# A change to a kernel

A Trainium2 kernel in raw Bass. Each change is traced through the code before it is run; then its result is given, and at the end why.

## The inputs

From the reference program:

~~~python
D_MODEL = 1024
BATCH = 1
SEQ = 1024
DEPTH = 1
CHUNK = 64
HEAD_DIM = 64
SB_HEADS = D_MODEL // 4 // HEAD_DIM
SB_WIDTH = SB_HEADS * HEAD_DIM
SB_BLOCK = 128
LRU_WIDTH = D_MODEL // 2
LRU_BLOCKS = 8
LRU_BLOCK_DIM = LRU_WIDTH // LRU_BLOCKS
LRU_C = 8.0
CONV_WIDTH = 4
SWA_HEADS = D_MODEL // 4 // HEAD_DIM
SWA_KV_HEADS = 2
SWA_GROUP = SWA_HEADS // SWA_KV_HEADS
SWA_WIDTH = SWA_HEADS * HEAD_DIM
SWA_KV_WIDTH = SWA_KV_HEADS * HEAD_DIM
WINDOW = 128
WINDOW_CHUNKS = WINDOW // CHUNK
REL_BUCKETS = 32
REL_MAX_DIST = 128
D_MIX = SB_WIDTH + LRU_WIDTH + SWA_WIDTH
D_IN = 3 * SB_WIDTH + 2 * LRU_WIDTH + SWA_WIDTH + 2 * SWA_KV_WIDTH
D_FF = 4 * D_MODEL
EPS = 1e-6
NEG_INF = -1e30
kernel_name = "hymba_style_sb_rglru_swa_encoder"
_drawn_inputs = setup_inputs
def setup_inputs(seed: int = 0) -> dict:
    key = jax.random.key(seed)
    ks = jax.random.split(key, 20)
    f32 = jnp.float32
    L = DEPTH
    def nrm(k, shape, scale):
        return jax.random.normal(k, shape, f32) * scale
    def gain(k, shape):
        return 1.0 + 0.05 * jax.random.normal(k, shape, f32)
    a0 = jax.random.uniform(ks[10], (L, LRU_WIDTH), f32, 0.9, 0.999)
    return {
        "x": jax.random.normal(ks[0], (BATCH, SEQ, D_MODEL), f32),
        "g_pre_mix": gain(ks[1], (L, D_MODEL)),
        "w_in": nrm(ks[2], (L, D_MODEL, D_IN), D_MODEL ** -0.5),
        "conv_w": nrm(ks[3], (L, CONV_WIDTH, LRU_WIDTH), CONV_WIDTH ** -0.5),
        "conv_b": nrm(ks[4], (L, LRU_WIDTH), 0.01),
        "lru_wa": nrm(ks[5], (L, LRU_BLOCKS, LRU_BLOCK_DIM, LRU_BLOCK_DIM), LRU_BLOCK_DIM ** -0.5),
        "lru_ba": nrm(ks[6], (L, LRU_WIDTH), 0.01),
        "lru_wx": nrm(ks[7], (L, LRU_BLOCKS, LRU_BLOCK_DIM, LRU_BLOCK_DIM), LRU_BLOCK_DIM ** -0.5),
        "lru_bx": nrm(ks[8], (L, LRU_WIDTH), 0.01),
        "lru_lambda": jnp.log(a0) - jnp.log1p(-a0),
        "swa_sinks": nrm(ks[9], (L, SWA_HEADS), 0.5),
        "rel_bias": nrm(ks[11], (REL_BUCKETS, SWA_HEADS), 0.5),
        "g_group": gain(ks[12], (L, D_MIX)),
        "w_out": nrm(ks[13], (L, D_MIX, D_MODEL), D_MIX ** -0.5),
        "g_post_mix": gain(ks[14], (L, D_MODEL)),
        "g_pre_mlp": gain(ks[15], (L, D_MODEL)),
        "w_ff_in": nrm(ks[16], (L, D_MODEL, D_FF), D_MODEL ** -0.5),
        "w_ff_out": nrm(ks[17], (L, D_FF, D_MODEL), D_FF ** -0.5),
        "g_post_mlp": gain(ks[18], (L, D_MODEL)),
    }
def setup_inputs(seed=0):
    import zlib
    import numpy as np
    out = dict(_drawn_inputs(seed))
    spreads = {}
    factors = {'lru_ba': 41.591, 'lru_bx': 29.392, 'swa_sinks': 200.0}
    for name, (base, spread) in spreads.items():
        noise = np.random.default_rng([zlib.crc32(name.encode()), seed]).standard_normal(out[name].shape)
        drawn = base * np.exp(spread * noise) if base else spread * noise
        out[name] = __import__('jax').numpy.asarray(drawn.astype(out[name].dtype))
    for name, factor in factors.items():
        out[name] = (out[name] * factor).astype(out[name].dtype)
    return out
~~~

## The kernel

This version passes the check below. Parts that the changes do not touch are left out, as marked.

~~~python
# ... lines 1 to 3 stand in the diff
import concourse.bass as bass
from concourse import mybir
F32 = mybir.dt.float32
F32R = mybir.dt.float32r
U32 = mybir.dt.uint32
ALU = mybir.AluOpType
ACT = mybir.ActivationFunctionType
AX_X = mybir.AxisListType.X
P = 128
BANK = 512
S = 1024
D = 1024
HEAD = 64
CHUNK = 64
# ... lines 18 to 23 left out
CONV_WIDTH = 4
# ... lines 25 to 27 left out
TOK = S // P
KD = D // P
HALVES = S // BANK
GRANULE = 256
IN_COLS = [768, 1024, 1280, 1536, 0, 256, 1792, 2048, 512]
N_IN = len(IN_COLS)
# ... lines 34 to 40 left out
FRESH = (P1, P2, P5)
A_SLOTS, B_SLOTS = 3, 4
COLUMNS = {"g_pre_mix": KD, "g_pre_mlp": KD, "g_group": KD, "conv_w": CONV_WIDTH * LRU_TILES,
# ... lines 44 to 61 stand in the diff
        ACT_AT, W_AT, STAGE_AT, Y_AT, X_AT, WORK_AT, CONST_AT = (
            base, base + 64 * K, base + 96 * K, base + 104 * K, base + 136 * K,
            base + 176 * K, base + 200 * K)
# ... lines 65 to 67 left out
        def const(name, width):
            t = at(name, [P, width], cursor[0])
            cursor[0] += (4 * width + 31) // 32 * 32
            return t
        def sem(name):
            return ctx.enter_context(nc.semaphore(name))
        act_hi = at("act_hi", [P, KD, S], ACT_AT, F32R)
        act_lo = at("act_lo", [P, KD, S], ACT_AT + 32 * K, F32R)
# ... lines 76 to 116 left out
        work = at("work", [P, 6, S], WORK_AT)
        ident = const("ident", P)
        ones = const("ones", 1)
        rs_row = const("rs_row", S)
        bias_band = const("bias_band", 2 * P)
        columns_c = const("columns_c", sum(COLUMNS.values()))
        first = [sum(list(COLUMNS.values())[:i]) for i in range(len(COLUMNS))]
        g_pre_mix_c, g_pre_mlp_c, g_group_c, conv_w_c, conv_b_c, ba_c, bx_c, lam_c = (
            columns_c[:, at:at + width] for at, width in zip(first, COLUMNS.values()))
        norm_x, eps_row = conv_w_c[:, 0:TOK], conv_w_c[:, TOK:2 * TOK]
        lru_cols = const("lru_cols", 3 * LRU_TILES)
# ... lines 128 to 134 stand in the diff
        var_b = const("var_b", TOK)
        var = const("var", 3 * TOK)
        ln_var = const("ln_var", 3 * TOK)
        rs0 = const("rs0", 3 * TOK)
        rs_t = const("rs_t", 3 * TOK)
        rstd = const("rstd", 3 * TOK)
        m_row = const("m_row", 4 * TOK)
        sink_e = const("sink_e", 4 * TOK)
# ... lines 143 to 152 stand in the diff
        win_p = (work[:, 4, :], work[:, 5, :], work[:, 1, :], work[:, 0, :])
        win_bank = (4, 6, 4, 6)
        x_loaded = [sem(f"x_loaded{i}") for i in range(4)]
        xt_loaded = [sem(f"xt_loaded{i}") for i in range(len(XT_PARTS))]
        columns_loaded, rel_loaded, sinks_loaded = (
            sem("columns_loaded"), sem("rel_loaded"), sem("sinks_loaded"))
        stage_loaded = [sem(f"stage_loaded{i}") for i in range(2)]
        window_w_loaded = sem("window_w_loaded")
        w_hi_ready, w_lo_ready = sem("w_hi_ready"), sem("w_lo_ready")
# ... lines 162 to 178 stand in the diff
        conv_ready, gates_ready, gate_sig = (
            sem("conv_ready"), sem("gates_ready"), sem("gate_sig"))
        gelu_poly, gelu_sig, gelu_used = sem("gelu_poly"), sem("gelu_sig"), sem("gelu_used")
# ... lines 182 to 288 left out
        def slot_free(eng, g):
            if 2 <= g < N_IN + 2:
                eng.wait_ge(proj_ready, 4 * (g - 1))
# ... lines 292 to 314 left out
        SQUARE_BANKS = ((0, 3), (1, 3), (0, 1))
# ... lines 316 to 364 left out
        def _(sp):
# ... lines 366 to 390 left out
            def load_turned(i):
                half, k0, k1 = XT_PARTS[i]
                toks = slice(BANK * half, BANK * (half + 1))
                sp.dma_start(xt[:, k0:k1, toks], x_turned[half, k0:k1]
                             .rearrange("k p n -> p k n"))\
                    .then_inc(xt_loaded[i], 16)
            def load_quarter(q):
                s, odd = divmod(q, 2)
                sp.dma_start(stage[:, s, BANK * odd:BANK * (odd + 1)]
                             .rearrange("p (k n) -> p k n", k=2),
                             w_first[q])\
                    .then_inc(stage_loaded[s] if odd else quarter_loaded[s], 16)
            load_quarter(0)
            load_turned(0)
            load_turned(1)
# ... lines 406 to 430 stand in the diff
                    sp.dma_start(gate_w[r:r + HEAD, blk // 2, col:col + HEAD], w[0, blk])\
                        .then_inc(gate_w_loaded, 16)
            for g in range(3, N_IN):
                load_in(g, w_in[0], IN_COLS[g])
            for n in range(2):
                load_out(N_IN + n, w_out[0], (2 * P, 4 * P), 512 * n)
            load_out_by_group(N_IN + 2, w_out[0], 0)
            load_out_by_group(N_IN + 3, w_out[0], 512)
# ... lines 439 to 443 left out
            sp.dma_start(rs_row[:, :], g_post_mix.partition_broadcast(P)).then_inc(rows_loaded, 16)
# ... lines 445 to 449 left out
            def block_of(s, i, j):
                at_chunk = CHUNK_FF * (s // 2)
                if s % 2:
                    rows, cols = at_chunk + BANK * i, BANK * j
                    w = w_ff_out[0]
                else:
                    rows, cols = BANK * i, at_chunk + BANK * j
# ... lines 457 to 471 left out
            sp.dma_start(rs_row[:, :], g_post_mlp.partition_broadcast(P)).then_inc(rows_loaded, 16)
# ... lines 473 to 495 left out
        def _(pool):
            n = [0]
            def after(ins):
                n[0] += 1
                ins.then_inc(pool_step, 1)
                pool.wait_ge(pool_step, n[0])
            after(nc.gpsimd.memset(ident[:, :], 0.0))
            nc.gpsimd.affine_select(out=ident[:, :], in_=ident[:, :], compare_op=ALU.not_equal,
                                    fill=1.0, base=0, pattern=[[-1, P]],
# ... lines 505 to 516 stand in the diff
                pool.wait_ge(proj_copied, tile_copied(2 + c // 2, c % 2))
                if c:
                    pool.wait_ge(gelu_used, c)
                after(nc.gpsimd.tensor_tensor(poly, g, g, ALU.mult))
                after(nc.gpsimd.tensor_scalar(poly, poly, 0.044715, 1.0, ALU.mult, ALU.add))
                nc.gpsimd.tensor_tensor(poly, poly, g, ALU.mult).then_inc(gelu_poly, 1)
            def sum_squares(grp, tiles):
                pool.wait_ge(grp_sq, sum(len(x) for x in GROUPS[:grp + 1]))
                while len(tiles) > 1:
                    for a, b in zip(tiles[0::2], tiles[1::2]):
                        ins = nc.gpsimd.tensor_tensor(a, a, b, ALU.add)
                        if len(tiles) > 2:
                            after(ins)
                    tiles = tiles[0::2]
                ins.then_inc(sq_summed, 1)
# ... lines 532 to 534 left out
            nc.gpsimd.affine_select(out=sb_mask[:, S - P:S], in_=sb_mask[:, S - P:S],
                                    compare_op=ALU.is_ge, fill=0.0, base=0, pattern=[[1, P]],
                                    channel_multiplier=-1).then_inc(tables_ready, 1)
            def keep_before(n):
                own = sb_w[:, n % 4, keys(n) - P:keys(n)]
                pool.wait_ge(beta_ready, n + 1)
                nc.gpsimd.affine_select(out=own, in_=own, compare_op=ALU.is_gt, fill=0.0,
                                        base=0, pattern=[[-1, P]], channel_multiplier=1)\
# ... lines 543 to 559 left out
        def _(pe):
# ... lines 561 to 567 left out
            def first_granule(half):
                whi, wlo = w_slot(w_hi, 0, "in"), w_slot(w_lo, 0, "in")
                toks = slice(BANK * half, BANK * (half + 1))
                def one_pass(k, w, act, first=False, last=False):
                    for n in range(2):
                        mm = nc.tensor.matmul(ps[:, proj_bank(0, n, half), :],
                                              w[:, k, P * n:P * (n + 1)], act[:, k, toks],
                                              start=first, stop=last, skip_group_check=True)
                        if last:
                            mm.then_inc(proj_ready, 1)
# ... lines 578 to 587 left out
            def feature_major(g, n, half, between={}):
                whi, wlo = w_slot(w_hi, g % 2, "in"), w_slot(w_lo, g % 2, "in")
                for k in range(KD):
                    cols = slice(P * n, P * (n + 1))
                    toks = slice(BANK * half, BANK * (half + 1))
                    mm = three_passes(ps[:, proj_bank(g, n, half), :],
                                      (whi[:, k, cols], wlo[:, k, cols]),
                                      (act_hi[:, k, toks], act_lo[:, k, toks]),
                                      k == 0, k == KD - 1)
                    if k in between:
                        between[k]()
                mm.then_inc(proj_ready, 1)
            def token_values(pair, between={}):
                whi, wlo = w_slot(w_hi, 0, "in"), w_slot(w_lo, 0, "in")
                bank = proj_bank(N_IN - 1, pair % 2, pair // 2)
                for i in range(2):
                    toks = slice(P * (2 * pair + i), P * (2 * pair + i + 1))
                    for k in range(KD):
                        mm = three_passes(ps[:, bank, GRANULE * i:GRANULE * (i + 1)],
                                          (act_hi[:, k, toks], act_lo[:, k, toks]),
                                          (whi[:, k, :], wlo[:, k, :]), k == 0, k == KD - 1, True)
# ... lines 609 to 621 stand in the diff
                    toks = slice(P * s, P * (s + 1))
                    mm = three_passes(ps[:, bank, :],
                                      (a_hi[:, k, toks], a_lo[:, k, toks]),
                                      (whi[:, k, :], wlo[:, k, :]), k == first, k == last)
                return mm
            pe.wait_ge(warm_ready, 1)
            for i in range(WARM_UP):
# ... lines 629 to 641 stand in the diff
                    for r in range(2):
                        rows = slice(HEAD * r, HEAD * (r + 1))
                        mm = nc.tensor.matmul(ps[:, 4 + 2 * r + half, :], gate_w[rows, c, :],
                                              work[rows, 0, BANK * half:BANK * (half + 1)],
                                              start=True, stop=True)
                mm.then_inc(gates_ready, 1)
            def square_turns(grp, squares):
                pe.wait_ge(sq_summed, grp + 1)
                for i in range(TOK):
                    mm = nc.tensor.transpose(ps[:, SQUARE_BANKS[grp][i // 4], P * (i % 4):P * (i % 4 + 1)],
                                             squares[:, P * i:P * (i + 1)], ident[:, :])
                mm.then_inc(grp_sum, 1)
            def turn_cv():
                pe.wait_ge(win_max, 4)
                for i in range(TOK):
                    mm = nc.tensor.transpose(ps[:, 6 + i // 4, P * (i % 4):P * (i % 4 + 1)],
                                             cv_t[:, P * i:P * (i + 1)], ident[:, :])
                mm.then_inc(cv_turned, 1)
            def window_scores(part):
                if part == 0:
                    pe.wait_ge(proj_copied, 4 * (C_KV + 1))
# ... lines 663 to 665 left out
                for i in range(TOK):
                    c = TOK * part + i
                    lo = max(0, CHUNK * (c - 1))
                    off = P - min(P, CHUNK * (c + 1) - lo)
                    for kv in range(2):
                        rows = slice(HEAD * kv, HEAD * (kv + 1))
                        mm = nc.tensor.matmul(
                            ps[:, win_bank[2 * part + kv] + i // 4,
                               P * (i % 4) + off:P * (i % 4 + 1)],
                            cq_t[rows, P * c:P * (c + 1)],
                            ck_t[rows, lo:CHUNK * (c + 1)], start=True, stop=True)
# ... lines 677 to 713 stand in the diff
                            window_scores(0)
                        if f == 4 * N_IN - 3:
                            pe.wait_ge(proj_copied, 4 * N_IN - 3)
                            square_turns(0, work[:, 0, :])
                            window_scores(1)
            def turn(i, c, n_blocks):
                for b in range(n_blocks):
                    mm = nc.tensor.transpose(ps[:, piece_bank(i), P * b:P * (b + 1)],
                                             c[:, P * b:P * (b + 1)], ident[:, :])
                mm.then_inc(turned_ready, 1)
# ... lines 724 to 734 left out
            def window_out(part, half):
# ... lines 736 to 742 left out
                for j in range(4):
# ... lines 744 to 746 left out
                    for kv in range(2):
                        rows = slice(HEAD * kv, HEAD * (kv + 1))
                        mm = nc.tensor.matmul(ps[rows, 6, P * j:P * (j + 1)], v[:, i, rows],
                                              turned_slot(2 * part + kv)[:, at_chunk],
                                              start=True, stop=True)
                mm.then_inc(win_out, 1)
            def scores(u):
                p, t = UNITS[u]
                if u == 0:
                    pe.wait_ge(proj_copied, 4 * N_IN)
# ... lines 757 to 761 left out
                for c in range(pieces(2 * u)):
                    cols = slice(BANK * c, min(BANK * (c + 1), keys(2 * u)))
                    for a in range(2):
                        rows = slice(HEAD * a, HEAD * (a + 1))
                        mm = nc.tensor.matmul(ps[:, 2 * a + c, 0:cols.stop - cols.start],
                                              sq_t[p][rows, P * t:P * (t + 1)],
                                              sk_t[p][rows, cols], start=True, stop=True)
                mm.then_inc(z_ready, 1)
# ... lines 770 to 776 left out
            def weighted(u):
                p, t = UNITS[u]
                if u == 0:
                    pe.wait_ge(proj_copied, 4 * N_IN)
# ... lines 781 to 785 left out
                for j in range(t + 1):
                    for a in range(2):
                        mm = nc.tensor.matmul(
# ... lines 789 to 792 left out
                mm.then_inc(pv_done, 1)
            def recurrent_out(n, ks=range(OUT_K)):
# ... lines 795 to 809 left out
                if ks[-1] == OUT_K - 1:
                    mm.then_inc(y_ready, 1)
# ... lines 812 to 843 left out
            def turn_hidden_inputs(ts):
                for t in ts:
# ... lines 846 to 857 left out
                    mm.then_inc(xt_ready, 1)
            for e, (s, g) in enumerate(OUT_ORDER):
# ... lines 860 to 864 left out
                for i, k in enumerate((2, 0)):
# ... lines 866 to 869 left out
                    token_major((N_IN + g) % 2, hi, lo, s, (k, k + 1), bank_out(n + i),
                                first=k, last=k + 1).then_inc(y_ready, 1)
# ... lines 872 to 886 left out
            def product(s, i):
                n = PRODUCTS * s + i
                last = n == N_PRODUCTS - 1
                for kk in range(2):
# ... lines 891 to 899 left out
                    for k in range(2):
                        for t in range(4):
# ... lines 902 to 907 left out
                            mm = half_product(s, n, kk, k, t, i in FRESH)
                            if kk == 1 and k == 1 and t % 2:
                                mm.then_inc(product_done, 1)
                    if kk == 0:
                        mm.then_inc(half_done, 1)
                if last:
                    for t in range(4):
                        for kk in range(2):
                            for k in range(2):
                                mm = half_product(s, n, kk, k, t, i in FRESH)
                        mm.then_inc(product_done, 1)
# ... lines 919 to 923 left out
            for i, bank in BY_TENSOR.items():
# ... lines 925 to 927 left out
                for c in range(2):
                    mm = nc.tensor.matmul(ps[:, bank + c, :], rstd_diag[:, i, :],
                                          out_gained[i // 2][:, i % 2, BANK * c:BANK * (c + 1)],
                                          start=False, stop=True, skip_group_check=True)
                mm.then_inc(sums_in_banks, 1)
        @block.scalar
        def _(act):
            n_step = [0]
            def after(ins):
                n_step[0] += 1
                ins.then_inc(act_step, 1)
                act.wait_ge(act_step, n_step[0])
# ... lines 940 to 951 left out
            def squares(i, junk, rows=None):
# ... lines 953 to 955 left out
                nc.scalar.activation(junk, y[:, i, :] if rows is None else rows, ACT.Square,
                                     accum_out=sumsq[:, i:i + 1]).then_inc(sumsq_ready, 1)
            def first_rsqrt(cols, used):
                act.wait_ge(sumsq_ready, n_squares[0])
                if used:
                    act.wait_ge(rs0_ready, used)
                    act.wait_ge(rstd_ready, used)
                after(nc.scalar.activation(ln_var[:, cols], sumsq[:, cols], ACT.Ln,
# ... lines 964 to 975 stand in the diff
                after(nc.scalar.activation(ln_var[:, cols], var[:, cols], ACT.Ln))
                nc.scalar.activation(rs0[:, cols], ln_var[:, cols], ACT.Exp, scale=-0.5)\
                    .then_inc(grp_rs0, 1)
# ... lines 979 to 985 left out
            def round_quarter(q):
                s, odd = divmod(q, 2)
                act.wait_ge(stage_loaded[s] if odd else quarter_loaded[s], 16)
                nc.scalar.copy(w_hi[:, 0, BANK * q:BANK * (q + 1)],
                               stage[:, s, BANK * odd:BANK * (odd + 1)])\
                    .then_inc(w_hi_ready if odd else quarter_hi, 1)
            act.dma_start(columns_c[:, :], columns).then_inc(columns_loaded, 16)
# ... lines 993 to 995 left out
            round_inputs(1)
            for q in range(1, 4):
                round_quarter(q)
# ... lines 999 to 1006 stand in the diff
            after(nc.scalar.activation(lam_t[:, :], lam_t[:, :], ACT.Exp))
            nc.scalar.activation(lam_t[:, :], lam_t[:, :], ACT.Ln, bias=1.0).then_inc(lam_ln, 1)
            act.wait_ge(eps_ready, 1)
            for i in range(TOK):
                if i % 2 == 0:
# ... lines 1012 to 1018 stand in the diff
                if c:
                    act.wait_ge(lru_done, c)
                    nc.scalar.activation(xr[:, c - 1, :], o_t[2 + c - 1], ACT.Square)\
                        .then_inc(grp_sq, 1)
                act.wait_ge(gates_ready, c + 1)
                for r in range(2):
                    rows = slice(HEAD * r, HEAD * (r + 1))
# ... lines 1026 to 1032 stand in the diff
                    other = slice(HEAD * (1 - r), HEAD * (2 - r))
                    nc.scalar.activation(cc[rows, :], ps[other, 4 + 2 * r:6 + 2 * r, :],
                                         ACT.Sigmoid, bias=bx_c[rows, c:c + 1])\
# ... lines 1036 to 1044 left out
                act.wait_ge(one_minus, c + 1)
                nc.scalar.activation(dd, dd, ACT.Sqrt).then_inc(root_ready, 1)
            def round_recurrent(k):
# ... lines 1048 to 1060 stand in the diff
                if g == N_IN - 2:
                    act.wait_ge(sq_folded, 2)
                    round_recurrent(1)
                    round_recurrent(2)
                if g == N_IN - 1:
                    nc.scalar.preload_act_table_set("natural_log_exp_and_others")
                    act.wait_ge(lru_done, LRU_TILES)
                    nc.scalar.activation(work[:, 0, :], o_t[5], ACT.Square).then_inc(grp_sq, 1)
# ... lines 1069 to 1073 left out
            def window_value_copies():
                act.wait_ge(cv_turned, 1)
                act.wait_ge(proj_ready, 4 * N_IN)
                for b in range(2):
                    nc.scalar.copy(cvtok[:, 4 * b:4 * b + 4, :], ps[:, 6 + b, :]).then_inc(cv_copied, 1)
            def window_exp(h):
                act.wait_ge(win_max, h + 1)
                for i in range(TOK):
                    own = win_p[h][:, P * i:P * (i + 1)]
                    ins = nc.scalar.activation(own, own, ACT.Exp,
                                               bias=m_row[:, TOK * h + i:TOK * h + i + 1],
                                               accum_out=den[:, TOK * h + i:TOK * h + i + 1])
                ins.then_inc(win_exp, 1)
# ... lines 1087 to 1089 left out
            def recurrent_row(n):
# ... lines 1091 to 1095 left out
                nc.scalar.activation(dst, ps[:, bank_out(n), :], ACT.Copy,
                                     scale=rstd[:, s:s + 1]).then_inc(row_copied, 1)
# ... lines 1098 to 1199 left out
            for n in range(2):
                nc.scalar.activation(work[:, 4 + n, :], o_t[n], ACT.Square).then_inc(grp_sq, 1)
# ... lines 1202 to 1260 left out
            def round_a(n, kk):
# ... lines 1262 to 1265 left out
                nc.scalar.copy(a_slot(half)[:, 0], src).then_inc(a_hi_ready, 1)
            def round_b(n, kk):
# ... lines 1268 to 1271 left out
                nc.scalar.copy(b_slot(half)[:, 0], src).then_inc(b_hi_ready, 1)
# ... lines 1273 to 1276 left out
            def evict(n):
# ... lines 1278 to 1288 left out
                for pair in range(2):
# ... lines 1290 to 1301 left out
                    else:
                        nc.scalar.copy(dst, ps[:, b:b + 2, :]).then_inc(act_evicted, 1)
# ... lines 1304 to 1408 left out
            act.wait_ge(rstd_ready, N_ROOTS + 1)
            for j in BY_TENSOR:
                nc.scalar.activation(rstd_diag[:, j, :], ident[:, :], ACT.Copy,
                                     scale=rstd[:, j:j + 1]).then_inc(diag_ready, 1)
# ... lines 1413 to 1419 left out
        def _(dve):
            n_step = [0]
            def after(ins):
                n_step[0] += 1
                ins.then_inc(dve_step, 1)
                dve.wait_ge(dve_step, n_step[0])
# ... lines 1426 to 1441 left out
            def rsqrt(cols, ready):
# ... lines 1443 to 1445 left out
                newton(cols).then_inc(rstd_ready, 1)
                dve.wait_ge(rstd_ready, ready)
            def turned_variance(grp):
                cols = slice(TOK * grp, TOK * (grp + 1))
                dve.wait_ge(grp_sum, grp + 1)
                for half, bank in enumerate(SQUARE_BANKS[grp]):
                    first = TOK * grp + 4 * half
                    ins = nc.vector.tensor_reduce(
# ... lines 1454 to 1492 left out
            after(nc.vector.tensor_scalar(decay_c[:, :], lam_c[:, :], -1.0, 0.0, ALU.mult, ALU.max))
            dve.wait_ge(lam_ln, 1)
            after(nc.vector.tensor_tensor(decay_c[:, :], decay_c[:, :], lam_t[:, :], ALU.add))
            after(nc.vector.tensor_scalar(neg_decay_c[:, :], decay_c[:, :], -LRU_C, None, ALU.mult))
# ... lines 1497 to 1509 stand in the diff
                ins = nc.vector.tensor_scalar(a, r, tap(CONV_WIDTH - 1), conv_b_c[:, c:c + 1],
                                              ALU.mult, ALU.add)
                for lag in range(1, CONV_WIDTH):
                    after(ins)
                    ins = nc.vector.scalar_tensor_tensor(
                        out=a[:, lag:], in0=r[:, 0:S - lag], scalar=tap(CONV_WIDTH - 1 - lag),
                        in1=a[:, lag:], op0=ALU.mult, op1=ALU.add)
                ins.then_inc(conv_ready, 1)
            def recurrent_input(c):
                a, b, cc, dd, e = (work[:, 0, :], xr[:, c, :], work[:, 1, :], work[:, 2, :],
                                   work[:, 3, :])
                dve.wait_ge(gate_sig, 4 * c + 4)
                after(nc.vector.tensor_tensor(cc, cc, a, ALU.mult))
# ... lines 1523 to 1543 left out
            def copy_scaled(g, half, n):
                dve.wait_ge(proj_ready, 4 * g + 2 * half + n + 1)
                toks = slice(BANK * half, BANK * (half + 1))
                src = ps[:, proj_bank(g, n, half), :]
                if g == N_IN - 1:
                    for i in range(2):
                        s = 2 * (2 * half + n) + i
                        ins = nc.vector.tensor_scalar(
                            vtok[:, s, :], src[:, GRANULE * i:GRANULE * (i + 1)],
                            norm_x[:, s:s + 1], None, ALU.mult)
                    ins.then_inc(proj_copied, 1)
                    return
                scale = SCALE if g in (4, CQ) else 1.0
                if g != CQ:
                    ins = nc.vector.scalar_tensor_tensor(
                        out=proj_tile(g, n)[:, toks], in0=src, scalar=scale, in1=rs_row[:, toks],
                        op0=ALU.mult, op1=ALU.mult)
                else:
                    own = cq_t[HEAD * n:HEAD * (n + 1), S * half:S * (half + 1)]\
                        .rearrange("p (c a q) -> p a c q", a=2, q=CHUNK)
                    for a in range(2):
                        rows = slice(HEAD * a, HEAD * (a + 1))
                        ins = nc.vector.scalar_tensor_tensor(
# ... lines 1567 to 1570 left out
                ins.then_inc(proj_copied, 1)
# ... lines 1572 to 1579 left out
            def shift_v():
                dve.wait_ge(cv_copied, 2)
                nc.vector.memset(cvshift[0:CHUNK, 0, :], 0.0).then_inc(cv_shifted, 1)
                nc.vector.tensor_copy(cvshift[0:CHUNK, 1:TOK, :], cvtok[CHUNK:P, 0:TOK - 1, :])\
                    .then_inc(cv_shifted, 1)
                nc.vector.tensor_copy(cvshift[CHUNK:P, :, :], cvtok[0:CHUNK, :, :])\
                    .then_inc(cv_shifted, 1)
            def window_max(h):
# ... lines 1588 to 1593 left out
                elif h == 3:
                    dve.wait_ge(grp_sum, 1)
                band = bias_band[:, P * (h % 2):P * (h % 2 + 1)].unsqueeze(1)
# ... lines 1597 to 1603 stand in the diff
                    nc.vector.tensor_tensor(s[:, 0, CHUNK:P], scores[:, 0, CHUNK:P],
                                            band[:, 0, CHUNK:P], ALU.add)
                after(nc.vector.tensor_tensor(s[:, first:, :], scores[:, first:, :],
                                              band.to_broadcast([P, TOK - first, P]), ALU.add))
                after(nc.vector.tensor_reduce(m, s, AX_X, ALU.max))
                nc.vector.tensor_scalar(m, m, sink_c[:, h % 2:h % 2 + 1], -1.0, ALU.max, ALU.mult)\
                    .then_inc(win_max, 1)
            def window_norm(h):
# ... lines 1612 to 1614 left out
                after(nc.vector.tensor_tensor(d, d, sink_e[:, TOK * h:TOK * (h + 1)], ALU.add))
                after(nc.vector.reciprocal(d, d))
# ... lines 1617 to 1674 left out
            dve.wait_ge(tables_ready, 2)
# ... lines 1676 to 1944 left out
            def final_root(cols, roots, count):
                dve.wait_ge(rs0_ready, N_ROOTS + roots)
                newton(cols).then_inc(rstd_ready, 1)
                dve.wait_ge(rstd_ready, N_ROOTS + count)
# ... lines 1949 to 1971 left out
            after(final_variance(slice(4, 6)))
# ... lines 1973 to 1975 left out
            final(5)
            gained_half(7, 0)
            after(final_variance(slice(6, 8)))
# ... lines 1979 to 1985 stand in the diff
        v = np.asarray(inputs[name])[0].reshape(-1, P)
        if name == "g_group":
            last = v[-2:].reshape(2, 2, HEAD).transpose(1, 0, 2).reshape(2, P)
# ... lines 1989 to 1995 stand in the diff
            "w_first": np.ascontiguousarray(
                np.asarray(inputs["w_in"])[0][:, IN_COLS[0]:IN_COLS[0] + GRANULE]
                .reshape(4, 2, P, GRANULE).transpose(0, 2, 1, 3))}
def kernel(**inputs):
    import concourse.bacc as bacc
    from concourse.bass_utils import run_bass_kernel_spmd
    nc = bacc.Bacc("TRN2", target_bir_lowering=False, num_devices=1)
    arrays, args = {}, []
    more = laid_out(inputs)
    for name in [*INPUTS, *more]:
        a = more[name] if name in more else np.ascontiguousarray(inputs[name])
        arrays[f"in_{name}"] = a
        args.append(nc.dram_tensor(f"in_{name}", a.shape, mybir.dt.from_np(a.dtype),
                                   kind="ExternalInput").ap())
# ... lines 2010 to 2013 left out
~~~

## The check

Each version is built for the chip and then run in the instruction-level simulator with its race detector on. The run must end, and the outputs must be finite and agree with the reference within bounds. A version can fail by a data race, a semaphore race, a deadlock, NaN or inf, wrong values, a read of memory that it has not written, or a refusal by the build. The simulator fills memory that was never written with NaN and refuses most reads of bytes that still belong to an earlier tile. The race detector takes semaphore waits and drains, with what follows from them, as order. Queue order serves between TensorE's matmuls and transposes, except in the row-tile case below; on another engine it does not order a compute instruction's write after an earlier compute instruction's read, whatever the distance. It also counts as data races, when nothing orders them, two engines on one PSUM bank and 32-partition quadrant, reads included; two matmuls from different row tiles of one tiling mode into one bank and quadrant; and two Pool instructions in which different Q7 cores both read or both write the same 16 partitions, the cores being counted from each operand's start partition. A wait on an engine's compute instruction covers its earlier compute instructions. Most reads of SBUF or PSUM bytes last written under another tensor's name are refused, padding included.

## Change 1, to the kernel above

~~~diff
--- before.py
+++ after.py
@@ -1,3 +1,4 @@
+import itertools
 import math
 from contextlib import ExitStack
 import numpy as np
@@ -44,18 +45,21 @@
            "conv_b": LRU_TILES, "lru_ba": LRU_TILES, "lru_bx": LRU_TILES, "lru_lambda": LRU_TILES}
 REL_BUCKETS = 32
 REL_SPAN = 3 * CHUNK - 1
-def bucket_onehot():
+def bucket_runs():
     starts = [0, 1, 2, 3, 4, 5, 6, 7, 8, 12, 16, 23, 32, 46, 64, 91]
-    table = np.zeros((REL_BUCKETS, REL_SPAN + 1), np.float32)
-    for m in range(REL_SPAN):
-        rel = m - (2 * CHUNK - 1)
-        bucket = sum(abs(rel) >= s for s in starts) - 1
-        table[bucket + (REL_BUCKETS // 2 if rel > 0 else 0), m] = 1.0
-    return table
-def encoder_layer(nc, x, w_in, lru_wa, lru_wx, swa_sinks, rel_bias, w_out, g_post_mix, w_ff_in,
-                  w_ff_out, g_post_mlp, onehot, x_turned, columns, w_first, out):
+    half = REL_BUCKETS // 2
+    buckets = [sum(abs(m - (2 * CHUNK - 1)) >= s for s in starts) - 1
+               + (half if m > 2 * CHUNK - 1 else 0) for m in range(REL_SPAN)]
+    runs = []
+    for b, ms in itertools.groupby(range(REL_SPAN), key=lambda m: buckets[m]):
+        ms = list(ms)
+        runs.append((ms[0], len(ms), b))
+    return runs
+def encoder_layer(nc, x, w_in, lru_wa, lru_wx, swa_sinks, w_out, g_post_mix, w_ff_in,
+                  w_ff_out, g_post_mlp, rel_by_head, x_turned, columns, w_first, out):
     h_dram = nc.dram_tensor("h_spill", [S, D], F32, kind="Internal").ap()
-    rel_dram = nc.dram_tensor("rel_row", [4, REL_SPAN + 1], F32, kind="Internal").ap()
+    rel_dram = nc.dram_tensor("rel_rows", [4, CHUNK, REL_SPAN + 1], F32, kind="Internal").ap()
+    rs_dram = nc.dram_tensor("rs_tokens", [S], F32, kind="Internal").ap()
     with ExitStack() as ctx:
         K = 1024
         base = (nc.sbuf_base + 31) // 32 * 32
@@ -128,7 +132,8 @@
         lam_t, decay_c, neg_decay_c = (
             lru_cols[:, LRU_TILES * i:LRU_TILES * (i + 1)] for i in range(3))
         sink_c = const("sink_c", 2)
-        rel_c = const("rel_c", 4)
+        rel_c = const("rel_c", REL_BUCKETS)
+        rel_row = const("rel_row", REL_SPAN + 1)
         eps_c = const("eps_c", 1)
         sumsq = const("sumsq", TOK)
         sumsq_b = const("sumsq_b", TOK)
@@ -143,10 +148,6 @@
         den = const("den", 4 * TOK)
         assert cursor[0] <= nc.sbuf_top
         gate_w = work[:, 5, 0:LRU_TILES * P].rearrange("p (c f) -> p c f", c=LRU_TILES)
-        onehot_c = work[0:REL_BUCKETS, 0, 0:REL_SPAN + 1]
-        rel_row = work[0:4, 1, 0:REL_SPAN + 1]
-        flip = work[0:CHUNK, 3, 0:P]
-        rel_slide = work[0:CHUNK, 2, 0:4 * P].rearrange("p (h k) -> p h k", h=4)
         ps = ctx.enter_context(nc.psum_tensor("ps", [P, 8, BANK], F32))
         wt_slots = (work[:, 4, :], work[:, 5, :], rs_row)
         warm = work[:, 4, 0:P]
@@ -162,17 +163,16 @@
         quarter_loaded = [sem(f"quarter_loaded{i}") for i in range(2)]
         quarter_hi, quarter_lo = sem("quarter_hi"), sem("quarter_lo")
         warm_ready = sem("warm_ready")
-        tables_ready, flip_ready = sem("tables_ready"), sem("flip_ready")
+        tables_ready = sem("tables_ready")
         ident_ready = sem("ident_ready")
         gate_w_loaded = sem("gate_w_loaded")
-        rel_summed, rel_copied, rel_stored, rel_back = (
-            sem("rel_summed"), sem("rel_copied"), sem("rel_stored"), sem("rel_back"))
-        band_ready, band_copied = sem("band_ready"), sem("band_copied")
+        rel_spread, rel_stored, band_loaded = (
+            sem("rel_spread"), sem("rel_stored"), sem("band_loaded"))
         lam_abs, lam_ln, lam_done = sem("lam_abs"), sem("lam_ln"), sem("lam_done")
         sumsq_ready, rs0_ready, rstd_ready = (
             sem("sumsq_ready"), sem("rs0_ready"), sem("rstd_ready"))
-        rs_spread, rs_row_ready, eps_ready = (
-            sem("rs_spread"), sem("rs_row_ready"), sem("eps_ready"))
+        rs_stored, rs_row_ready, eps_ready = (
+            sem("rs_stored"), sem("rs_row_ready"), sem("eps_ready"))
         xt_ready, u_hi_ready, u_lo_ready = (
             sem("xt_ready"), sem("u_hi_ready"), sem("u_lo_ready"))
         proj_ready, proj_copied = sem("proj_ready"), sem("proj_copied")
@@ -406,25 +406,34 @@
             for q in range(1, 4):
                 load_quarter(q)
                 load_turned(q + 1)
-            sp.dma_start(onehot_c, onehot).then_inc(rel_loaded, 16)
-            sp.dma_start(rel_c[0:REL_BUCKETS, :], rel_bias).then_inc(rel_loaded, 16)
+            sp.dma_start(rel_c[0:4, :], rel_by_head).then_inc(rel_loaded, 16)
             load_turned(5)
             load_turned(6)
             load_in(1, w_in[0], IN_COLS[1])
             for i in range(4):
                 sp.dma_start(y[:, 2 * i:2 * i + 2, :], x[0, 2 * P * i:2 * P * (i + 1), :]
                              .rearrange("(i p) d -> p i d", p=P)).then_inc(x_loaded[i], 16)
-            sp.wait_ge(rel_copied, 1)
-            sp.dma_start(rel_dram, rel_row).then_inc(rel_stored, 16)
+            sp.wait_ge(rel_spread, 1)
+            sp.dma_start(rel_dram[:, :, 0:REL_SPAN], rel_row[0:4, 0:REL_SPAN].unsqueeze(1)
+                         .to_broadcast([4, CHUNK, REL_SPAN])).then_inc(rel_stored, 16)
             sp.wait_ge(rel_stored, 16)
-            sliding = bass.AP(rel_dram.tensor, 0, [[1, CHUNK], [REL_SPAN + 1, 4], [1, P]])
-            sp.dma_start(rel_slide, sliding).then_inc(rel_back, 16)
+            head = CHUNK * (REL_SPAN + 1)
+            for a in range(2):
+                sliding = bass.AP(rel_dram.tensor, head * a + CHUNK - 1,
+                                  [[REL_SPAN, CHUNK], [2 * head, 2], [1, P]])
+                sp.dma_start(bias_band[HEAD * a:HEAD * (a + 1), :]
+                             .rearrange("p (v k) -> p v k", v=2), sliding).then_inc(band_loaded, 16)
             for h in range(4):
                 kv, a = divmod(h, 2)
                 sp.dma_start(sink_c[HEAD * a:HEAD * (a + 1), kv:kv + 1],
                              swa_sinks[:, h:h + 1].partition_broadcast(HEAD))\
                     .then_inc(sinks_loaded, 16)
             load_in(2, w_in[0], IN_COLS[2])
+            sp.wait_ge(rstd_ready, 1)
+            sp.dma_start(rs_dram.rearrange("(i p) -> p i", p=P), rstd[:, 0:TOK],
+                         allow_slow_non_contiguous=True).then_inc(rs_stored, 16)
+            sp.wait_ge(rs_stored, 16)
+            sp.dma_start(rs_row[:, :], rs_dram.partition_broadcast(P)).then_inc(rs_row_ready, 16)
             for m, w in enumerate((lru_wa, lru_wx)):
                 for blk in range(2 * LRU_TILES):
                     r, col = HEAD * (blk % 2), HEAD * ((m + blk) % 2)
@@ -505,12 +514,11 @@
                                     channel_multiplier=1).then_inc(ident_ready, 1)
             nc.gpsimd.memset(eps_c[:, :], EPS).then_inc(eps_ready, 1)
             nc.gpsimd.memset(ones[:, :], 1.0).then_inc(tables_ready, 1)
-            after(nc.gpsimd.memset(flip, 0.0))
-            nc.gpsimd.affine_select(out=flip.rearrange("p (a q) -> p a q", a=2),
-                                    in_=flip.rearrange("p (a q) -> p a q", a=2),
-                                    compare_op=ALU.not_equal, fill=1.0, base=-(CHUNK - 1),
-                                    pattern=[[0, 2], [1, CHUNK]],
-                                    channel_multiplier=1).then_inc(flip_ready, 1)
+            pool.wait_ge(rel_loaded, 16)
+            for first, width, bucket in bucket_runs():
+                ins = nc.gpsimd.tensor_copy(rel_row[0:4, first:first + width],
+                                            rel_c[0:4, bucket:bucket + 1].to_broadcast([4, width]))
+            ins.then_inc(rel_spread, 1)
             for c in range(LRU_TILES):
                 g = xr[:, 4 + c, :]
                 poly = work[:, 4, :]
@@ -609,13 +617,6 @@
                         if KD * i + k in between:
                             between[KD * i + k]()
                 mm.then_inc(proj_ready, 1)
-            def spread_norms():
-                pe.wait_ge(rstd_ready, 1)
-                pe.wait_ge(tables_ready, 1)
-                for i in range(TOK):
-                    mm = nc.tensor.transpose(ps[:, 5 + 2 * (i // 4), P * (i % 4):P * (i % 4 + 1)],
-                                             rstd[:, i:i + 1].to_broadcast([P, P]), ident[:, :])
-                mm.then_inc(rs_spread, 1)
             def token_major(slot, a_hi, a_lo, s, ks, bank, first=0, last=OUT_K - 1):
                 whi, wlo = w_slot(w_hi, slot, "out"), w_slot(w_lo, slot, "out")
                 for k in ks:
@@ -629,13 +630,11 @@
                 nc.tensor.matmul(ps[:, 7, P * (i % 4):P * (i % 4 + 1)], warm, warm,
                                  start=True, stop=True)
             pe.wait_ge(ident_ready, 1)
-            pe.wait_ge(flip_ready, 1)
             def gates(c):
                 pe.wait_ge(conv_ready, c + 1)
                 if c == 0:
                     pe.wait_ge(proj_copied, 8)
                     pe.wait_ge(gate_w_loaded, 16 * 16)
-                    pe.wait_ge(band_copied, 2)
                 else:
                     pe.wait_ge(gate_sig, 4 * c)
                 for half in range(HALVES):
@@ -677,37 +676,22 @@
                 mm.then_inc(win_scores, 1)
             for half in range(HALVES):
                 first_granule(half)
-                if half == 0:
-                    pe.wait_ge(rel_loaded, 32)
-                    nc.tensor.matmul(ps[0:4, 4, 0:REL_SPAN + 1], rel_c[0:REL_BUCKETS, :], onehot_c,
-                                     start=True, stop=True).then_inc(rel_summed, 1)
             for g in range(1, N_IN):
                 pe.wait_ge(w_lo_ready, 2 * (g + 1))
                 for half in range(HALVES):
                     for n in range(2):
                         f = 4 * g + 2 * half + n
-                        if f == 4:
-                            pe.wait_ge(rel_copied, 1)
-                        elif f == 6:
-                            pe.wait_ge(rs_row_ready, 1)
-                        elif f >= 8:
+                        if f >= 8:
                             pe.wait_ge(proj_copied, f - 7 if g == 2 else f - 3)
                         if f == 4 * N_IN - 1:
                             pe.wait_ge(grp_var, 1)
                             token_values(3, {11: turn_cv})
                         elif g == N_IN - 1:
                             token_values(2 * half + n)
-                        elif f == 5:
-                            feature_major(g, n, half, {2: spread_norms})
                         elif f == GATES_AFTER[-1] + 1:
                             feature_major(g, n, half, {1: lambda: gates(LRU_TILES - 1)})
                         else:
                             feature_major(g, n, half)
-                        if f == 8:
-                            pe.wait_ge(proj_copied, 8)
-                            pe.wait_ge(rel_back, 16)
-                            nc.tensor.matmul(ps[:, 5, :], flip, work[0:CHUNK, 2, 0:4 * P],
-                                             start=True, stop=True).then_inc(band_ready, 1)
                         if 4 * g + 2 * half + n in GATES_AFTER[:-1]:
                             gates(GATES_AFTER.index(4 * g + 2 * half + n))
                         if f == 4 * N_IN - 4:
@@ -964,12 +948,6 @@
                                            scale=1.0 / D, bias=eps_c[:, :]))
                 nc.scalar.activation(rs0[:, cols], ln_var[:, cols], ACT.Exp, scale=-0.5)\
                     .then_inc(rs0_ready, 1)
-            def spread_copy():
-                act.wait_ge(rs_spread, 1)
-                for half in range(2):
-                    ins = nc.scalar.copy(rs_row[:, BANK * half:BANK * (half + 1)],
-                                         ps[:, 5 + 2 * half, :])
-                ins.then_inc(rs_row_ready, 1)
             def group_rsqrt(grp):
                 cols = slice(TOK * grp, TOK * (grp + 1))
                 act.wait_ge(grp_var, grp + 1)
@@ -999,8 +977,6 @@
                 round_inputs(q + 1)
             round_inputs(5)
             round_inputs(6)
-            act.wait_ge(rel_summed, 1)
-            nc.scalar.copy(rel_row, ps[0:4, 4, 0:REL_SPAN + 1]).then_inc(rel_copied, 1)
             split_hi(1, 1)
             nc.scalar.preload_act_table_set("natural_log_exp_and_others")
             act.wait_ge(lam_abs, 1)
@@ -1012,7 +988,6 @@
                     act.wait_ge(x_loaded[i // 2], 16)
                 squares(i, work[:, 4, :])
             first_rsqrt(slice(0, TOK), 0)
-            spread_copy()
             def recurrent(c):
                 a, b, cc, dd, poly = (work[:, 0, :], xr[:, c, :], work[:, 1, :], work[:, 2, :],
                                       work[:, 4, :])
@@ -1026,7 +1001,6 @@
                     nc.scalar.activation(b[rows, :], ps[rows, 4 + 2 * r:6 + 2 * r, :], ACT.Sigmoid,
                                          bias=ba_c[rows, c:c + 1]).then_inc(gate_sig, 1)
                 if c == 0:
-                    act.wait_ge(band_copied, 2)
                     act.wait_ge(lam_done, 1)
                 for r in range(2):
                     rows = slice(HEAD * r, HEAD * (r + 1))
@@ -1048,13 +1022,6 @@
                 nc.scalar.activation(f_hi[:, k, :], o_t[2 + k], ACT.Copy,
                                      scale=g_group_c[:, 2 + k:3 + k]).then_inc(mix_hi, 1)
             for g in range(N_IN):
-                if g == 2:
-                    act.wait_ge(band_ready, 1)
-                    by_head = ps[:, 5, :].rearrange("p (v a k) -> p v a k", v=2, a=2)
-                    for a in range(2):
-                        rows = slice(HEAD * a, HEAD * (a + 1))
-                        nc.scalar.copy(bias_band[rows, :].rearrange("p (v k) -> p v k", v=2),
-                                       by_head[rows, :, a, :]).then_inc(band_copied, 1)
                 for c in range(LRU_TILES):
                     if GATES_AFTER[c] // 4 == g:
                         recurrent(c)
@@ -1497,13 +1464,11 @@
             nc.vector.tensor_scalar(decay_c[:, :], decay_c[:, :], LRU_C, None,
                                     ALU.mult).then_inc(lam_done, 1)
             rsqrt(slice(0, TOK), 1)
-            dve.wait_ge(rs_row_ready, 1)
+            dve.wait_ge(rs_row_ready, 16)
             def convolution(c):
                 a, r = work[:, 0, :], xr[:, c, :]
                 dve.wait_ge(proj_copied, tile_copied(c // 2, c % 2))
-                if c == 0:
-                    dve.wait_ge(band_copied, 2)
-                else:
+                if c:
                     dve.wait_ge(lru_done, c)
                 def tap(w):
                     return conv_w_c[:, LRU_TILES * w + c:LRU_TILES * w + c + 1]
@@ -1597,7 +1562,7 @@
                 scores = ps[:, b:b + 2, :].rearrange("p b n -> p (b n)")\
                     .rearrange("p (i k) -> p i k", k=P)
                 if h == 0:
-                    dve.wait_ge(band_copied, 2)
+                    dve.wait_ge(band_loaded, 32)
                 first = int(h < 2)
                 if first:
                     nc.vector.memset(s[:, 0, 0:CHUNK], NEG_INF)
@@ -1979,7 +1944,7 @@
             final_root(slice(6, 8), 5, 3)
             final(6)
             final(7)
-INPUTS = ["x", "w_in", "lru_wa", "lru_wx", "swa_sinks", "rel_bias", "w_out", "g_post_mix", "w_ff_in",
+INPUTS = ["x", "w_in", "lru_wa", "lru_wx", "swa_sinks", "w_out", "g_post_mix", "w_ff_in",
           "w_ff_out", "g_post_mlp"]
 def laid_out(inputs):
     def in_tiles(name):
@@ -1989,7 +1954,7 @@
             v = np.concatenate([v[:-2], last])
         return v.T
     by_partition = [in_tiles(name) for name in COLUMNS]
-    return {"onehot": bucket_onehot(),
+    return {"rel_by_head": np.ascontiguousarray(np.asarray(inputs["rel_bias"]).T),
             "x_turned": np.ascontiguousarray(np.asarray(inputs["x"])[0].reshape(2, BANK, KD, P)
                                              .transpose(0, 2, 3, 1)),
             "columns": np.ascontiguousarray(np.concatenate(by_partition, axis=1)),
~~~

### Trace

1. Hunks in diff order.
   - `bucket_onehot` becomes `bucket_runs`; the signature swaps `rel_bias` and `onehot` for `rel_by_head`. `rel_dram` becomes [4,64,192], and `rs_dram` [1024] is new.
   - Constants: `rel_c` grows from 4 to 32 wide, and `rel_row` (192 wide) is new. The views `onehot_c`, `rel_row`, `flip` and `rel_slide` in `work` rows 0 to 3 go.
   - Semaphores: `flip_ready`, the `rel_summed`/`rel_copied`/`rel_back` chain, `band_*` and `rs_spread` go. `rel_spread`, `band_loaded` and `rs_stored` come.
   - SP: the table is stored 64 times per head and read back into `bias_band`. `rstd` goes through `rs_dram` to `rs_row`.
   - Pool: run copies replace the `flip` table.
   - PE: the one-hot matmul (bank 4), `spread_norms` (banks 5 and 7), the flip matmul (bank 5) and their waits go.
   - ACT: three copies go, with their waits.
   - DVE: `rs_row_ready` is awaited at 16, `band_copied` waits go, and `window_max` waits `band_loaded` 32.
   - Host: `INPUTS` and `laid_out` change.

2. Arguments. `INPUTS` now runs x, w_in, lru_wa, lru_wx, swa_sinks, w_out, g_post_mix, w_ff_in, w_ff_out, g_post_mlp; then `more` gives rel_by_head, x_turned, columns, w_first. The signature has the same order. `rel_bias` (32,4) transposed is (4,32), the shape of `rel_c[0:4, :]`.

3. Runs. At m=0, rel=-127 and all 16 starts are met, so the bucket is 15. At m=127, rel=0 and the bucket is 0. At m=128, rel=1 gives 1+16=17. At m=190, rel=63 meets 14 starts, giving 13+16=29. The runs tile columns 0 to 190, and each value matches the old one-hot. Column 191 is unwritten; is it read? The store takes `rel_row[0:4, 0:REL_SPAN]`, columns 0 to 190, so no.

4. Pool copies. `pool.wait_ge(rel_loaded, 16)` meets the single remaining increment of 16. Every copy reads `rel_c` and writes `rel_row`, both from partition 0, in disjoint columns, so only core 0 touches the four partitions. Both operands are SBUF. `ins.then_inc(rel_spread, 1)` sits on the last copy, and a wait on it covers earlier ones. No `after` is needed.

5. Sliding read. `head` = 64·192 = 12288. The address for p, v, k is head·(a+2v) + 63 + 191p + k, which is row p, column 63-p+k.
   - p=0: columns 63 to 190. p=31: 32 to 159. p=63: 0 to 127. Column 191 is never met.
   - The largest address is 36864+63+12033+127 = 49087, below 49152.
   - Old result: `flip` took slide row 63-p, hence column 63-p+k. The old `by_head` had head 2v+a. Both agree with the new form.
   - The repeated source of the store is legal; the Trainium skill's DMA page lets a source repeat. SP waits `rel_stored` 16 before reading back.
   - Two DMAs share `band_loaded`, but 32 is the full total, so intermediate counts cannot satisfy the wait.

6. Norm path. `rs_dram.rearrange("(i p) -> p i", p=P)` puts `rstd[p,i]` at token 128i+p, the order of the old transposes. `rs_stored` 16 orders the read back, as the skill's DMA page requires of dependent DMAs. The broadcast gives [128,1024] for `rs_row`. The strided last dimension makes 1024 four-byte descriptors, 64 on each of 16 engines, far below 65,535; the keyword `allow_slow_non_contiguous=True` acknowledges it.

7. Is the SP wait on `rstd_ready` a cycle? It stands after `load_in(2)` and before the gate weights.
   - `rstd_ready` needs DVE `rsqrt(slice(0, TOK), 1)`, which needs ACT `first_rsqrt`, the `y` loads, `lam` and `split_hi(1, 1)`. All their loads precede the wait.
   - `load_in(2)` may need granule 1 consumed from `stage`, which is 8 KiB, exactly one granule. Could DVE's low half for granule 1 come after its `rs_row_ready` wait? In the old code `spread_norms` ran inside f=5, after `pe.wait_ge(w_lo_ready, 4)`, and DVE's old wait depended on it. So that low half precedes DVE's wait; otherwise the passing version would have locked. The same argument covers granule 1's high half.
   - PE at f=4 to 7 needs nothing new from SP. The gate weights are first needed at `gates(0)`.
   The cycle does not exist in the printed dependencies.

8. Overwriting `rs_row`. It is also `wt_slots[2]`. Does the DMA race with any earlier users? SP waits `rstd_ready`, incremented by DVE after its earlier work, and DVE reached it through `rs0_ready` from ACT, issued after `round_inputs(6)`. Both engines' earlier accesses are covered. Later `copy_scaled` reads follow DVE's `rs_row_ready` 16. The later load of `g_post_mix` has its waits in omitted lines, as before.

9. Reading `rstd[:, 0:TOK]` by DMA against later DVE writes: SP waits `rs_stored`, then the second DMA raises `rs_row_ready`, which DVE awaits. Ordered.

10. Removed PE waits.
   - f=4 `rel_copied` guarded bank 4 from ACT's read; that reader is gone.
   - f=6 `rs_row_ready` guarded the spread banks; the spread is gone.
   - `proj_copied` 8 after f=8 guarded the band matmul, also gone. f=8 to 11 still wait `proj_copied` 1 to 4; f=12 waits 9.
   - `gates(0)` writes banks 4 to 7 behind `proj_copied` 8, so copies from f=4 to 7 are done.
   - `tables_ready` 1 went with `spread_norms`; the `ident` used by transposes stays behind `ident_ready`.

11. Removed ACT and DVE waits. `convolution(0)` writes `work[:, 0, :]`; the old `onehot_c` reader is gone, and `tile_copied` remains. `recurrent(0)` writes `work` rows 1 and 2, whose table users are gone. The Pool `poly` write in row 4 follows `proj_copied`, which follows `rs_row_ready`, hence ACT's squares junk. The `gate_w` DMA into row 5 follows `rstd_ready`, a stronger order than the old `rel_copied`.

12. Space of constants after `CONST_AT`, in bytes: 512+32+4096+1024+224+64 = 5952; sink 32, `rel_c` 128, `rel_row` 768, eps 32, two sums 64, `var_b` 32 make 7008; five of 96 make 7488; three of 128 make 7872. The old total was 7008, so growth is 864. From base+200 KiB that leaves 320 bytes below 208 KiB, the skill's approximate usable figure. It fits if `sbuf_base` is small and no omitted constant intervenes; the initial cursor and exact top are not printed. This stays a risk for the assertion.

13. Weighing. No data, semaphore or PSUM fault follows from the printed lines, and the values match. The remaining exposure is the space assertion, then the unseen waits in `load_in`. The riskiest new access is the DMA overwrite of `rs_row`; `sp.wait_ge(rstd_ready, 1)` closes it before, and `dve.wait_ge(rs_row_ready, 16)` after. The forecast is a pass.

Verdict before the run: it passes the check (chance of passing: 75 in 100).

### Result

The version failed with a data race.

~~~text
RaceCondition: Single-core race (core 0)
WRITE(work_96) without proper synchronization with prior op READ(work_96) which is PE instruction #8, but this WRITE is only synchronized with PE instructions through #0.
Prior Instruction I-508 :  PE Matmult out=[dt.float32@ps_set+3968:[[4096, 128], [1, 128]]] in=[dt.float32@work_96_set+4096:[[6144, 128], [1, 128]], dt.float32@work_96_set+4096:[[6144, 128], [1, 128]]] start_tensor_calc=True stop_tensor_calc=True tile_size=(128, 128) tile_position=(0, 0) 
Current Instruction I-5843 : ACT Activation wait:S[x_loaded0]>=16 out=[dt.float32@work_96_set+4096:[[6144, 128], [1, 1024]], dt.float32@sumsq_107_set:[[8, 128], [1, 1]]] in=[dt.float32@y_83_set:[[8192, 128], [1, 1024]], 0, 1, 0] func=ActivationFunctionType.Square  update:S[sumsq_ready]++1
~~~

## Trying a fix

The message sets the ACT `Square` write of `work` at offset 4096, row 4, against PE instruction #8, a matmul reading `warm = work[:, 4, 0:P]`; the "through #0" is the ACT write's order with PE. PE runs the `WARM_UP` matmuls, then `first_granule(0)`. The old one-hot matmul followed and raised `rel_summed`; ACT awaited it before `squares(i, work[:, 4, :])`, which covered every warm-up read. Change 1 removed `act.wait_ge(rel_summed, 1)`, and `x_loaded`, `lam_abs` and `eps_ready` do not replace it. It is enough that ACT awaits a PE instruction after the warm-up. `proj_ready` at 1, raised in `first_granule(0)`, serves without a new semaphore, and one wait before the loop covers all eight squares. Pool's later `poly` writes to row 4 already follow `proj_copied`.

~~~diff
--- before.py
+++ after.py
@@ -984,4 +984,5 @@
             nc.scalar.activation(lam_t[:, :], lam_t[:, :], ACT.Ln, bias=1.0).then_inc(lam_ln, 1)
             act.wait_ge(eps_ready, 1)
+            act.wait_ge(proj_ready, 1)
             for i in range(TOK):
                 if i % 2 == 0:
~~~

A wait on `proj_ready` covers all earlier PE instructions, hence each read of `warm`. No cycle should arise: ACT formerly waited at an earlier point for a matmul placed after the whole of `first_granule(0)`. The count only grows, all by PE, and no constant is added. The build got past the space assertion. The remaining risk is another order that `rel_summed`, `band_copied` or `rs_spread` carried into left-out lines; a pass is more likely. Chance of passing: 82 in 100.

The patched version passed the check.

The run confirms that one PE-to-ACT wait clears the race with the rest of the change kept, and that no second fault which the check finds lay behind it; the patched version was not run on a chip. The patch cures the fault. It also holds the squares until PE completes the first of the products in `first_granule(0)` that raise `proj_ready`, which is more than the warm-up reads need, though the deleted wait asked for more still. An increment on the last warm-up matmul, awaited there instead, would order only the warm-up reads.

## Why change 1 failed

The rule is the check's: a write needs a semaphore wait or a drain, or what follows from one, after an earlier read on another engine. The Trainium skill's overview also says that engines synchronize only through semaphores. Before the change the deleted ACT wait protected the row. On a chip the overwrite could only alter warm-up products in bank 7. No printed line is seen to use those products, and `gates` later writes the whole of bank 7 with `start=True`; since `proj_bank` is not printed, it is likely but not shown that no visible harm follows.

The trace in hindsight. Steps 11 and 13 went wrong. Step 11, on "Removed ACT and DVE waits", never took up the deleted ACT line `act.wait_ge(rel_summed, 1)`; step 1 names only its chain. Step 11 treated the ACT squares' junk as an earlier access that Pool must follow, and did not ask who read row 4 before those squares. The printed `warm = work[:, 4, 0:P]` and the warm-up matmul answer that.

Step 11 also called `rstd_ready` "a stronger order than the old `rel_copied`" for row 5. The old chain covered PE through the one-hot matmul, and in the failing version no printed line shows that `rstd_ready` did. Step 13's claim that no data fault follows from the printed lines was therefore false, and so was its forecast.

Step 10's account of the removed PE waits holds. Step 12's space worry did not materialize: the build got through to simulation, and the patched version, which adds no constant, passed.

To carry over. When a change deletes a wait along with the work it guarded, list what else that wait ordered through queue order on the signalling engine, including earlier scratch reads such as warm-up matmuls, and check that each is still ordered by a remaining wait or drain; add one only where none is left.
